# A change to a kernel

A Trainium2 kernel in raw Bass for eight cores. Each change is traced through the code before it is run; then its result is given, and at the end why.

## The inputs

From the reference program:

~~~python
D_MODEL = 1024
BATCH = 4
SEQ = 4096
DEPTH = 1
DA_HEADS = 8
DA_HEAD_DIM = D_MODEL // DA_HEADS // 2
DA_V_DIM = 2 * DA_HEAD_DIM
DA_QK_WIDTH = DA_HEADS * 2 * DA_HEAD_DIM
DA_V_WIDTH = DA_HEADS * DA_V_DIM
Q_BLOCK = 128
ML_HEADS = 4
ML_V_DIM = D_MODEL // ML_HEADS
ML_QK_DIM = ML_V_DIM // 2
ML_QK_WIDTH = ML_HEADS * ML_QK_DIM
ML_V_WIDTH = ML_HEADS * ML_V_DIM
ML_CHUNK = 64
CONV_WIDTH = 4
N_BRANCHES = 2
D_FF = 4 * D_MODEL
EPS = 1e-6
SPLIT_SIZES = (DA_QK_WIDTH, DA_QK_WIDTH, DA_V_WIDTH,
               ML_QK_WIDTH, ML_QK_WIDTH, ML_V_WIDTH, 2 * ML_HEADS, ML_V_WIDTH,
               N_BRANCHES * D_MODEL)
D_IN = int(sum(SPLIT_SIZES))
SPLIT_POINTS = [int(s) for s in np.cumsum(SPLIT_SIZES)[:-1]]
def setup_inputs(seed: int = 0) -> dict:
    key = jax.random.key(seed)
    ks = jax.random.split(key, 20)
    nrm = jax.random.normal
    L = DEPTH
    f_bias = jnp.linspace(3.0, 6.0, ML_HEADS)[None, :] + 0.01 * nrm(ks[3], (L, ML_HEADS))
    i_bias = 0.1 * nrm(ks[4], (L, ML_HEADS))
    return {
        "x": nrm(ks[0], (BATCH, SEQ, D_MODEL), jnp.float32),
        "norm_mix_g": 1.0 + 0.02 * nrm(ks[1], (L, D_MODEL)),
        "w_in": nrm(ks[2], (L, D_MODEL, D_IN)) * D_MODEL ** -0.5,
        "b_gates": jnp.concatenate([i_bias, f_bias], axis=-1),
        "conv_w": nrm(ks[5], (L, CONV_WIDTH, 2 * ML_QK_WIDTH)) * CONV_WIDTH ** -0.5,
        "conv_b": 0.01 * nrm(ks[6], (L, 2 * ML_QK_WIDTH)),
        "lam": 0.1 * nrm(ks[7], (L, 4, DA_HEAD_DIM)),
        "da_norm_g": 1.0 + 0.02 * nrm(ks[8], (L, DA_V_WIDTH)),
        "ml_norm_g": 1.0 + 0.02 * nrm(ks[9], (L, ML_V_WIDTH)),
        "b_merge": 0.01 * nrm(ks[10], (L, N_BRANCHES * D_MODEL)),
        "w_branch_a": nrm(ks[11], (L, DA_V_WIDTH, D_MODEL)) * DA_V_WIDTH ** -0.5,
        "w_branch_m": nrm(ks[12], (L, ML_V_WIDTH, D_MODEL)) * ML_V_WIDTH ** -0.5,
        "w_out": nrm(ks[13], (L, D_MODEL, D_MODEL)) * D_MODEL ** -0.5,
        "norm_mlp_g": 1.0 + 0.02 * nrm(ks[14], (L, D_MODEL)),
        "w_ff1": nrm(ks[15], (L, D_MODEL, D_FF)) * D_MODEL ** -0.5,
        "w_ff2": nrm(ks[16], (L, D_FF, D_MODEL)) * D_FF ** -0.5,
        "norm_final_g": 1.0 + 0.02 * nrm(ks[17], (D_MODEL,)),
    }
~~~

## The kernel

This version passes the check below. Parts that the changes do not touch are left out, as marked.

~~~python
import math
import contextlib
import numpy as np
import concourse.bass as bass
import concourse.mybir as mybir
from concourse.bass_utils import run_bass_kernel_spmd
F32 = mybir.dt.float32
BF16 = mybir.dt.bfloat16
AF = mybir.ActivationFunctionType
ALU = mybir.AluOpType
AX = mybir.AxisListType
S = 4096
D = 1024
NT = 32
NPAIR = 16
# ... lines 16 to 23 left out
    def on(self, inst, k=1):
        inst.then_inc(self.h, k)
        self.n += k
        return self.n
class Arena:
    def __init__(self, big, base, limit):
        self.big = big
        self.off = base
        self.limit = limit
    def take(self, shape, dt):
        n = 1
        for s in shape[1:]:
            n *= s
        esz = 4 if dt == F32 else 2
        nbytes = n * esz
        off = self.off
        self.off += (nbytes + 63) // 64 * 64
        assert self.off <= self.limit, (self.off, self.limit)
        v = self.big[:, off // 2: off // 2 + nbytes // 2]
        if dt == F32:
            v = v.bitcast(F32)
        if len(shape) == 3:
            v = v.rearrange("p (a b) -> p a b", a=shape[1])
        elif len(shape) == 4:
            v = v.rearrange("p (a b c) -> p a b c", a=shape[1], b=shape[2])
        return v
PP_CW = 0
PP_CB = 32
# ... lines 52 to 69 left out
def build():
# ... lines 71 to 82 left out
    kaugd = nc.dram_tensor("kaug", [4, S], F32, kind="ExternalInput").ap()
    qaugd = nc.dram_tensor("qaug", [8, 4, S // 2], F32, kind="ExternalInput").ap()
    out = nc.dram_tensor("out", [S // 2, D], F32, kind="ExternalOutput").ap()
    with contextlib.ExitStack() as es:
        TOT = 205 * 1024
        big = es.enter_context(nc.sbuf_tensor("big", [128, TOT // 2], BF16))
        psum = es.enter_context(nc.psum_tensor("psum", [128, 8, 512], F32))
        emit(nc, big, psum, TOT, xl, w_in, w_a, w_m, w_o, w_1, w_2, vb, ppd, cst, mkd, kaugd, qaugd, out)
    return nc
def emit(nc, big, psum, TOT, xl, w_in, w_a, w_m, w_o, w_1, w_2, vb, ppd, cst, mkd, kaugd, qaugd, out):
    pe, dve, act, pool, sp = nc.tensor, nc.vector, nc.scalar, nc.gpsimd, nc.sync
    def sig(name):
        return Sig(nc, name)
    def bank(i):
        return psum[:, i, :]
# ... lines 98 to 103 left out
    CA = Arena(big, 0, 12800)
# ... lines 105 to 111 left out
    small = CA.take([128, 64], F32)
    gbcA = CA.take([128, 1024], F32)
# ... lines 114 to 116 left out
    R3 = R2 + 32768
    T0 = R3 + 32768
    hT = Arena(big, R1, R2).take([128, 8, S], BF16)
    aT = Arena(big, R2, R3).take([128, 8, S // 2], BF16)
    mT = Arena(big, R3, T0).take([128, 8, S // 2], BF16)
    hT5 = hT.rearrange("p k (q e t) -> p k q e t", q=NPAIR, e=2)
    fe = pp[:, PP_FE:PP_FE + 1]
    fo = pp[:, PP_FO:PP_FO + 1]
    v_self = sig('v_self')
    a_self = sig('a_self')
# ... lines 127 to 132 left out
    TA = Arena(big, T0, TOT)
# ... lines 134 to 147 left out
        cst_sp.on(e.dma_start(out=trif, in_=cst[:, 128:256]), 16)
        cst_sp.on(e.dma_start(out=onesf, in_=cst[:, 256:384]), 16)
        cst_sp.on(e.dma_start(out=pp, in_=ppd), 16)
        cst_sp.on(e.dma_start(out=lamb, in_=vb[:, VB_LAM:VB_LAM + 256].partition_broadcast(128)), 16)
        gA_ld.on(e.dma_start(out=gbcA, in_=vb[:, VB_MIX:VB_MIX + 1024].partition_broadcast(128)), 16)
# ... lines 153 to 158 left out
        cst_id.on(e.dma_start(out=identb, in_=cst[:, 0:128]), 16)
        cst_tr.on(e.dma_start(out=trib, in_=cst[:, 128:256]), 16)
        wif_ld.on(e.dma_start(out=Wif, in_=wslice(C_IF, 8)), 16)
# ... lines 162 to 165 left out
    def norm_act(e):
        e.wait_ge(lam_d.h, 2)
        lam_e.on(e.activation(out=small[:, 3:5], in_=small[:, 0:2], func=AF.Exp))
# ... lines 169 to 171 left out
        for i in range(NT):
# ... lines 173 to 177 left out
            e.wait_ge(a_self.h, c)
            c = a_self.on(e.activation(out=sc0[:, 4 * i + 1:4 * i + 2], in_=sc0[:, 4 * i:4 * i + 1],
                                       func=AF.Ln, scale=1.0 / D, bias=EPS))
            e.wait_ge(a_self.h, c)
# ... lines 182 to 186 left out
    def norm_dve(e):
        e.wait_ge(cst_sp.h, 64)
        v_self.on(e.tensor_tensor(out=lamb[:, 0:64], in0=lamb[:, 0:64], in1=lamb[:, 64:128], op=ALU.mult))
        c = v_self.on(e.tensor_tensor(out=lamb[:, 128:192], in0=lamb[:, 128:192], in1=lamb[:, 192:256], op=ALU.mult))
        e.wait_ge(v_self.h, c)
        lam_d.on(e.tensor_reduce(out=small[:, 0:1], in_=lamb[:, 0:64], axis=AX.X, op=ALU.add))
        lam_d.on(e.tensor_reduce(out=small[:, 1:2], in_=lamb[:, 128:192], axis=AX.X, op=ALU.add))
        e.wait_ge(lam_e.h, 1)
        v_self.on(e.scalar_tensor_tensor(out=small[:, 2:3], in0=small[:, 4:5], scalar=-LAM_INIT, in1=small[:, 3:4],
                                         op0=ALU.add, op1=ALU.subtract))
# ... lines 197 to 203 left out
        for i in range(NT):
# ... lines 205 to 209 left out
            n_hb.on(e.scalar_tensor_tensor(out=hb[i % 2], in0=xin[g % 2][:, tt, :], scalar=sc0[:, 4 * i + 2:4 * i + 3],
                                           in1=gbcA, op0=ALU.mult, op1=ALU.mult))
            if i % 2 == 0 and i >= 2:
                copy_out(i - 2)
        copy_out(NT - 2)
    def norm_pe(e):
        def gate_mm(i):
            for kc in range(8):
                ins = e.matmul(bank(6)[:, i * 8:(i + 1) * 8], lhsT=hT[:, kc, i * 128:(i + 1) * 128], rhs=Wif[:, kc, :],
# ... lines 219 to 221 left out
        for i in range(NT):
# ... lines 223 to 235 left out
        for i in range(NT - 4, NT):
# ... lines 237 to 241 left out
    MA = Arena(big, R2, R3)
    QTm2 = [MA.take([128, S], BF16) for _ in range(2)]
    KTm2 = [MA.take([128, S], BF16) for _ in range(2)]
    TA = Arena(big, T0, TOT)
# ... lines 246 to 250 left out
    W0 = T0 + 40960
    WA = Arena(big, W0, TOT)
# ... lines 253 to 258 left out
    pre = TA.take([128, NT, 8], F32)
    SPt_f = TA.take([128, NT * 4], F32)
    SPp_f = TA.take([128, NT * 4], F32)
    As_f = TA.take([128, NT * 4], F32)
    Ct_f = TA.take([128, NT * 4], F32)
    Gd_f = TA.take([128, NPAIR * 4], F32)
    tmpg_f = TA.take([128, NT * 4], F32)
# ... lines 266 to 271 left out
    Cn = v3(TA.take([128, NT * 4], F32))
# ... lines 273 to 277 left out
    Cbf = [TA.take([128, 258], BF16) for _ in range(2)]
    hpre = [TA.take([128, 256], F32) for _ in range(2)]
    og = [TA.take([128, 256], F32) for _ in range(2)]
    hn = TA.take([128, 256], F32)
    mtok = [TA.take([128, 256], BF16) for _ in range(2)]
# ... lines 283 to 288 stand in the diff
    wv_ld = [sig('wv_ld0'), sig('wv_ld1')]
    wo_ld = [sig('wo_ld0'), sig('wo_ld1')]
    g_mm = sig('g_mm')
    g_pre = sig('g_pre')
    g_sp = sig('g_sp')
# ... lines 294 to 300 left out
    q_h = sig('q_h')
# ... lines 302 to 304 left out
    q_o = sig('q_o')
# ... lines 306 to 317 left out
    m_c = sig('m_c')
    m_hp = sig('m_hp')
    m_rs = sig('m_rs')
    m_t = sig('m_t')
    m_tr = sig('m_tr')
    m_o = sig('m_o')
    def pairs():
        for h in range(4):
            for p in range(NPAIR):
                yield h, p, h * NPAIR + p
    def n_upd(j):
        return j + 1 - (j + 1) // NPAIR
# ... lines 330 to 335 stand in the diff
    def load_qk(e, h):
        for wi, c0 in ((0, C_MQ), (1, C_MK)):
            wqk_ld[h % 2][wi].on(e.dma_start(out=Wqk[h % 2][wi], in_=wslice(c0 + h * 128, 128)), 16)
    def load_vo(e, h):
        wv_ld[h % 2].on(e.dma_start(out=Wv[h % 2], in_=wslice(C_MV + h * 256, 256)), 16)
        wo_ld[h % 2].on(e.dma_start(out=Wo[h % 2], in_=wslice(C_MO + h * 256, 256)), 16)
    def mlstm_pool(e):
        def halo(n):
            h, wi, tb = blk(n)
            tl, up = tail[wi][tb % 2], Uh[n % 3]
            e.wait_ge(q_u.h, n + 1)
            if tb == 0:
                c = h_self.on(e.memset(tl[:, 0], 0.0))
            else:
                c = h_self.on(e.tensor_copy(out=tl[:, 0], in_=tail[wi][(tb - 1) % 2][:, 2]))
            e.wait_ge(h_self.h, c)
            for eo in range(1 + wi):
                prev, cur = (fo, fe) if eo == 0 else (fe, fo)
                h_self.on(e.tensor_scalar(out=htmp, in0=tl[:, 0:2, 1 - eo, :], scalar1=prev, scalar2=None, op0=ALU.mult))
                c = h_self.on(e.tensor_scalar(out=up[:, :, eo, 0:3], in0=tl[:, 1:3, 1 - eo, :], scalar1=cur, scalar2=None, op0=ALU.mult))
                e.wait_ge(h_self.h, c)
                ins = e.tensor_tensor(out=up[:, :, eo, 0:3], in0=up[:, :, eo, 0:3], in1=htmp, op=ALU.add)
                if eo == wi:
                    q_h.on(ins)
# ... lines 360 to 366 left out
        for j in range(64):
# ... lines 368 to 374 left out
            if j == 52:
                e.wait_ge(q_mm.h, 48)
                e.wait_ge(m_v.h, 48)
                load_wd(e, 0)
            if j + LEAD - 1 < 64:
                halo(j + LEAD - 1)
    def mlstm_pe(e):
# ... lines 382 to 386 left out
        def qk_mm(n):
            h, wi, tb = blk(n)
            if tb == 0:
# ... lines 390 to 394 left out
            for kc in range(8):
                ins = e.matmul(bank(2 if n % 2 else 7), lhsT=Wqk[h % 2][wi][:, kc, :], rhs=hT[:, kc, tb * 512:(tb + 1) * 512],
                               start=(kc == 0), stop=(kc == 7))
            q_mm.on(ins)
        def stage_a(h, p, j):
# ... lines 400 to 406 left out
            for jj in range(2):
# ... lines 408 to 412 left out
            if p % 2 == 0:
                e.wait_ge(q_o.h, 16 * h + p + 2)
# ... lines 415 to 435 left out
        def stage_b(h, p, j):
# ... lines 437 to 440 left out
            if j:
                e.wait_ge(m_hp.h, j)
            if p:
                e.wait_ge(m_c.h, n_upd(j - 1))
# ... lines 445 to 456 left out
        def stage_b2(j):
            e.wait_ge(m_t.h, j + 1)
            if j:
                e.wait_ge(m_o.h, j)
# ... lines 461 to 479 left out
    def mlstm_act(e):
        e.wait_ge(g_pre.h, 1)
        c = a_self.on(e.activation(out=tmpg, in_=pre[:, :, 4:8], func=AF.Exp, scale=-1.0))
        e.wait_ge(a_self.h, c)
        g_sp.on(e.activation(out=SPt, in_=tmpg, func=AF.Ln, bias=1.0))
# ... lines 485 to 487 left out
        g_out.on(e.activation(out=As, in_=tmpg, func=AF.Exp))
        g_out.on(e.activation(out=Ct, in_=psB, func=AF.Exp, scale=-1.0, bias=math.log(128.0 ** -0.5)))
        g_out.on(e.activation(out=Gd, in_=psG, func=AF.Exp, scale=-1.0))
        def taps(n):
            h, wi, tb = blk(n)
# ... lines 493 to 496 left out
            if n >= 3:
                e.wait_ge(q_cv.h, n - 2)
                e.wait_ge(q_o.h, n - 2)
            if n >= 4:
                e.wait_ge(q_h.h, n - 1)
            a_self.on(e.copy(out=Uh[n % 3][:, :, 0:ne, 3:131], in_=ps[:, :, 0:ne, :]))
            q_u.on(e.copy(out=tail[wi][tb % 2][:, 1:3], in_=ps[:, :, :, 125:128]))
            q_t.on(e.activation(out=cacc2[n % 3][:, :, 0:ne, :], in_=ps[:, :, 0:ne, :], func=AF.Identity,
                                scale=pp[:, PP_CW + cc * 4 + 3:PP_CW + cc * 4 + 4], bias=pp[:, PP_CB + cc:PP_CB + cc + 1]))
        def exp_qk(n):
            ne = 1 + n % 2
            e.wait_ge(q_cv.h, n + 1)
            if n >= 3:
                e.wait_ge(q_o.h, n - 2)
            sg_ = stt[n % 3][:, :, 0:ne, :]
            c = a_self.on(e.activation(out=sg_, in_=cacc2[n % 3][:, :, 0:ne, :], func=AF.Exp, scale=-1.0))
            e.wait_ge(a_self.h, c)
            c = a_self.on(e.activation(out=sg_, in_=sg_, func=AF.Ln, bias=1.0))
            e.wait_ge(a_self.h, c)
            q_sg.on(e.activation(out=sg_, in_=sg_, func=AF.Exp, scale=-1.0))
        def stage_a(h, p, j):
# ... lines 518 to 522 left out
            for jj in range(2):
                i = 2 * p + jj
                m_va.on(e.activation(out=Va[s][:, jj, 0:256], in_=bank(0)[:, jj * 256:(jj + 1) * 256], func=AF.Copy,
                                     scale=As[:, i, h:h + 1]))
            e.wait_ge(m_og.h, j + 1)
            if j >= 2:
                e.wait_ge(m_t.h, j - 1)
# ... lines 530 to 532 left out
            e.wait_ge(a_self.h, c)
            m_os.on(e.activation(out=og[s], in_=og[s], func=AF.Exp, scale=-1.0))
        def stage_b(h, p, j):
# ... lines 536 to 541 left out
            e.wait_ge(m_hp.h, j + 1)
            c = a_self.on(e.activation(out=junkm, in_=hpre[p % 2], func=AF.Square, accum_out=s_[:, 4:5]))
            e.wait_ge(a_self.h, c)
            c = a_self.on(e.activation(out=s_[:, 5:6], in_=s_[:, 4:5], func=AF.Ln, scale=1.0 / 256, bias=EPS))
            e.wait_ge(a_self.h, c)
            m_rs.on(e.activation(out=s_[:, 6:7], in_=s_[:, 5:6], func=AF.Exp, scale=-0.5))
        def stage_b2(j):
            h, p = j // NPAIR, j % NPAIR
            e.wait_ge(m_tr.h, j + 1)
# ... lines 551 to 570 left out
    def mlstm_dve(e):
        e.wait_ge(g_mm.h, NT)
        e.wait_ge(bg_ld.h, 16)
        g_pre.on(e.tensor_tensor(out=pre, in0=bank(6)[:, 0:256].rearrange("p (i g) -> p i g", g=8),
                                 in1=bg.unsqueeze(1).broadcast_to([128, NT, 8]), op=ALU.add))
        e.wait_ge(g_sp.h, 1)
        g_spd.on(e.tensor_scalar(out=v4(SPp_f)[:, :, 0, :], in0=v4(SPt_f)[:, :, 1, :], scalar1=fe, scalar2=None, op0=ALU.mult))
        g_spd.on(e.tensor_scalar(out=v4(SPp_f)[:, :, 1, :], in0=v4(SPt_f)[:, :, 0, :], scalar1=fo, scalar2=None, op0=ALU.mult))
        g_spd.on(e.tensor_tensor(out=SPs, in0=v4(SPt_f)[:, :, 0, :], in1=v4(SPt_f)[:, :, 1, :], op=ALU.add))
# ... lines 580 to 582 left out
        g_tg.on(e.tensor_tensor(out=tmpg, in0=pre[:, :, 0:4], in1=psB, op=ALU.add))
        def conv_qk(n):
            h, wi, tb = blk(n)
            cc = h if wi == 0 else 4 + h
            e.wait_ge(q_t.h, n + 1)
            e.wait_ge(q_h.h, n + 1)
            ub = Uh[n % 3].rearrange("p q e t -> p (q e) t") if wi else Uh[n % 3][:, :, 0, :]
            ca = cacc2[n % 3].rearrange("p q e t -> p (q e) t") if wi else cacc2[n % 3][:, :, 0, :]
            for t in (2, 1, 0):
                ins = e.scalar_tensor_tensor(out=ca, in0=ub[:, :, t:t + 128], scalar=pp[:, PP_CW + cc * 4 + t:PP_CW + cc * 4 + t + 1],
                                             in1=ca, op0=ALU.mult, op1=ALU.add)
                if t:
                    c = v_self.on(ins)
                    e.wait_ge(v_self.h, c)
                else:
                    q_cv.on(ins)
        def silu_qk(n):
            h, wi, tb = blk(n)
# ... lines 601 to 608 left out
            q_o.on(e.tensor_tensor(out=dst, in0=ca, in1=sg_, op=ALU.mult))
        def stage_a(h, p, j):
# ... lines 611 to 619 left out
            m_mt.on(e.tensor_tensor(out=MTb[s][:, 0, :], in0=bank(1)[:, 256:384], in1=trib, op=ALU.mult))
            m_mt.on(e.tensor_scalar(out=MTb[s][:, 1, :], in0=bank(1)[:, 384:512], scalar1=fe, scalar2=None, op0=ALU.mult))
        def stage_b(h, p, j):
            if p < NPAIR - 1:
                e.wait_ge(m_u.h, n_upd(j))
                if n_upd(j) > 1:
                    e.wait_ge(m_c.h, n_upd(j) - 1)
                if p == 0:
                    m_e.on(e.tensor_copy(out=E[:, 0:257], in_=bank(5)[:, 0:257]))
                else:
                    e.wait_ge(m_e.h, n_upd(j) - 1)
                    m_e.on(e.scalar_tensor_tensor(out=E[:, 0:257], in0=E[:, 0:257], scalar=Gd[:, p - 1, h:h + 1],
                                                  in1=bank(5)[:, 0:257], op0=ALU.mult, op1=ALU.add))
# ... lines 633 to 635 left out
            c = v_self.on(e.tensor_scalar(out=s_[:, 0:1], in0=bank(4)[:, 256:257], scalar1=c_t, scalar2=1.0, op0=ALU.mult, op1=ALU.max))
            e.wait_ge(v_self.h, c)
            c = v_self.on(e.scalar_tensor_tensor(out=s_[:, 1:2], in0=bank(4)[:, 256:257], scalar=Cn[:, 2 * p, h:h + 1], in1=s_[:, 0:1],
                                                 op0=ALU.mult, op1=ALU.max))
            e.wait_ge(v_self.h, c)
            c = v_self.on(e.reciprocal(out=s_[:, 2:3], in_=s_[:, 1:2]))
            e.wait_ge(v_self.h, c)
            c = v_self.on(e.tensor_tensor(out=s_[:, 3:4], in0=s_[:, 2:3], in1=c_t, op=ALU.mult))
            e.wait_ge(v_self.h, c)
            if j >= 2:
                e.wait_ge(m_rs.h, j - 1)
            m_hp.on(e.tensor_scalar(out=hpre[p % 2], in0=bank(4)[:, 0:256], scalar1=s_[:, 3:4], scalar2=None, op0=ALU.mult))
        def stage_c(h, p, j):
            s_ = scm[p % 2]
            e.wait_ge(m_os.h, j + 1)
            e.wait_ge(m_hp.h, j + 1)
            e.wait_ge(m_rs.h, j + 1)
            if j == 0:
                e.wait_ge(gB_ld.h, 16)
            c = v_self.on(e.scalar_tensor_tensor(out=hn, in0=hpre[p % 2], scalar=s_[:, 6:7], in1=gbcB[:, h * 256:(h + 1) * 256],
                                                 op0=ALU.mult, op1=ALU.mult))
            e.wait_ge(v_self.h, c)
            if j >= 2:
                e.wait_ge(m_tr.h, j - 1)
            m_t.on(e.tensor_tensor(out=mtok[p % 2], in0=hn, in1=og[p % 2], op=ALU.mult))
# ... lines 661 to 665 left out
        c = v_self.on(e.tensor_scalar(out=Cn, in0=Ct, scalar1=-1.0, scalar2=None, op0=ALU.mult))
        e.wait_ge(v_self.h, c)
        order = list(pairs())
        stage_a(*order[0])
        for h, p, j in order:
            if j + 1 < 64:
                stage_a(*order[j + 1])
            stage_b(h, p, j)
            if j + LEAD - 1 < 64:
                conv_qk(j + LEAD - 1)
            stage_c(h, p, j)
# ... lines 677 to 687 stand in the diff
    rec = TA.take([128, 2, 4], F32)
    ssq = TA.take([128, 4], F32)
    lnq = TA.take([128, 4], F32)
    rsq = TA.take([128, 4], F32)
    assert TA.off <= W0
    TA = Arena(big, W0, TOT)
    Wd0 = [TA.take([128, 8, 128], BF16) for _ in range(4)]
    Wd1 = [TA.take([128, 8, 128], BF16) for _ in range(3)]
    osb = TA.take([128, 2, 4, 129], F32)
    of0 = TA.take([128, 4, 128], F32)
# ... lines 698 to 708 stand in the diff
    t_e = sig('t_e')
    t_av = sig('t_av')
    t_o = sig('t_o')
    t_sq = sig('t_sq')
    t_rs = sig('t_rs')
    t_ab = sig('t_ab')
# ... lines 715 to 726 stand in the diff
    def load_wm(e, dc):
        srcs = (wslice(C_MG + dc * 128, 128), wslice(C_MG + 1024 + dc * 128, 128), wsq(w_a, dc * 128, 128), wsq(w_m, dc * 128, 128))
        for j in range(4):
# ... lines 730 to 764 stand in the diff
                               start=True, stop=(r < 0))
                if r >= 0:
                    ins = e.matmul(bank(bk)[:, c0:c0 + 128], lhsT=identb, rhs=maskb[:, r % 2, :], start=False, stop=True)
                if r < 0:
                    t_s.on(ins)
                elif a:
                    t_s.on(ins, 2)
        def omm(h, m, i):
            T = 80 * h + 4 * m * (m + 1) + i
            r = i - 8 * m
            u0 = r // 2 if r >= 0 else 0
            if i == 0 and (h or m):
                e.wait_ge(t_o.h, 3 * (4 * h + m))
            if r >= 0:
                e.wait_ge(t_e.h, 2 * T + 2)
            for a in range(2):
# ... lines 781 to 848 stand in the diff
            e.wait_ge(t_sq.h, hm + 1)
            return a_self.on(e.activation(out=lnq, in_=ssq, func=AF.Ln, scale=1.0 / 128, bias=EPS))
        def rms_exp(hm, c):
            e.wait_ge(a_self.h, c)
            if hm:
                e.wait_ge(t_ab.h, 4 * hm)
            t_rs.on(e.activation(out=rsq, in_=lnq, func=AF.Exp, scale=-0.5))
        for h in range(8):
            for m in range(4):
                for i in range(8 * m + 8):
                    T = 80 * h + 4 * m * (m + 1) + i
                    c0 = (i - 8 * m) // 2 * 128 if i >= 8 * m else 0
                    if T >= 3:
                        e.wait_ge(t_av.h, T - 2)
                    if i >= 8 * m:
                        e.wait_ge(t_s.h, 2 * T + 2)
                        t_e.on(e.activation(out=Pb[T % 3][:, :, c0:512], in_=psum[:, 2 * (i % 2):2 * (i % 2) + 2, c0:512], func=AF.Exp,
                                            scale=0.125), 2)
                    else:
# ... lines 868 to 937 stand in the diff
    assert TA.off <= W0
    TA = Arena(big, T0 + 32768, W0)
    sg = [TA.take([128, 512], F32) for _ in range(2)]
    t1 = TA.take([128, 512], F32)
    t2 = TA.take([128, 512], F32)
    TA = Arena(big, W0 + 8192, TOT)
    Wm = [Wd0, [TA.take([128, 8, 128], BF16) for _ in range(4)]]
    Wout = [Arena(big, W0 + 16384 * s, TOT).take([128, 8, 512], BF16) for s in range(2)]
# ... lines 946 to 950 left out
    def merge_pool(e):
        wout_ld[1].on(e.dma_start(out=Wout[1], in_=wsq(w_o, 512, 512)), 16)
        for dc in range(8):
# ... lines 954 to 960 left out
            for m in range(4):
                it = 4 * dc + m
                e.wait_ge(c_t.h, 2 * it + 2)
                c_mg.on(e.tensor_tensor(out=mgT[:, dc, m * 512:(m + 1) * 512], in0=t1, in1=t2, op=ALU.add))
    def merge_pe(e):
        for dc in range(8):
            for m in range(4):
                it = 4 * dc + m
                b0 = 4 * (it % 2)
# ... lines 970 to 975 stand in the diff
                        else:
                            e.wait_ge(c_t.h, 2 * (it - 2) + j - 1)
                    for kc in range(8):
                        if j < 2:
                            rhs = hT5[:, kc, 4 * m:4 * m + 4, 0, :]
                        elif j == 2:
                            rhs = aT[:, kc, m * 512:(m + 1) * 512]
                        else:
                            rhs = mT[:, kc, m * 512:(m + 1) * 512]
                        ins = e.matmul(bank(b0 + j), lhsT=Wm[dc % 2][j][:, kc, :], rhs=rhs, start=(kc == 0), stop=(kc == 7))
                    c_mm.on(ins)
    def merge_act(e):
        for it in range(32):
            dc = it // 4
            for j in range(2):
                e.wait_ge(c_mm.h, 4 * it + j + 1)
                if it >= 1:
                    e.wait_ge(c_t.h, 2 * (it - 1) + j + 1)
                c_sg.on(e.activation(out=sg[j], in_=bank(4 * (it % 2) + j), func=AF.Sigmoid,
                                     bias=pp[:, PP_BM + 8 * j + dc:PP_BM + 8 * j + dc + 1]))
    def merge_dve(e):
        for it in range(32):
            for j, tt in ((0, t1), (1, t2)):
                e.wait_ge(c_mm.h, 4 * it + 2 + j + 1)
                e.wait_ge(c_sg.h, 2 * it + j + 1)
                if it >= 1:
                    e.wait_ge(c_mg.h, it)
                c_t.on(e.tensor_tensor(out=tt, in0=bank(4 * (it % 2) + 2 + j), in1=sg[j], op=ALU.mult))
    TA = Arena(big, T0 + 32768, W0)
    xin2 = [TA.take([128, 1024], F32) for _ in range(2)]
    TA = Arena(big, W0 + 8192, W0 + 16384)
# ... lines 1007 to 1009 left out
    x1 = Arena(big, R1, R2).take([128, NPAIR, 1024], F32)
    hmT = Arena(big, R2, R3).take([128, 8, S // 2], BF16)
    uT = Arena(big, T0, T0 + 32768).take([128, 8, S // 2], BF16)
# ... lines 1013 to 1021 left out
    def outp_sp(e):
        gA_ld.on(e.dma_start(out=gbcA, in_=vb[:, VB_MLP:VB_MLP + 1024].partition_broadcast(128)), 16)
        gB_ld.on(e.dma_start(out=gbcB, in_=vb[:, VB_FIN:VB_FIN + 1024].partition_broadcast(128)), 16)
# ... lines 1025 to 1031 left out
    def outp_pe(e):
# ... lines 1033 to 1042 left out
        def proj(t, half):
            if t == 0:
                e.wait_ge(wout_ld[half].h, 16)
            if t >= 2:
                e.wait_ge(o_x1.h, 2 * (t - 2) + half + 1)
# ... lines 1048 to 1057 left out
    def outp_act(e):
# ... lines 1059 to 1062 left out
        for t in range(NPAIR):
            e.wait_ge(o_x1.h, 2 * t + 2)
            c = a_self.on(e.activation(out=junk4, in_=x1[:, t, :], func=AF.Square, accum_out=scw[:, 4 * t:4 * t + 1]))
            e.wait_ge(a_self.h, c)
            c = a_self.on(e.activation(out=scw[:, 4 * t + 1:4 * t + 2], in_=scw[:, 4 * t:4 * t + 1], func=AF.Ln, scale=1.0 / D, bias=EPS))
            e.wait_ge(a_self.h, c)
# ... lines 1069 to 1072 left out
    def outp_dve(e):
# ... lines 1074 to 1077 left out
        def add(t):
            e.wait_ge(x2_ld[t % 2].h, 16 * (t // 2 + 1))
            for half in range(2):
                e.wait_ge(o_mm[half].h, t + 1)
# ... lines 1082 to 1097 left out
    TA = Arena(big, W0 + 16384, TOT)
    Wf = [Arena(big, o, TOT).take([128, 8, 1024], BF16) for o in (R3, R3 + 16384, W0)]
    outt = [TA.take([128, 1024], F32) for _ in range(2)]
    TA = Arena(big, T0 + 32768, W0)
# ... lines 1102 to 1130 left out
    def mlp_pool(e):
        load_wf(e, 2)
        for g in range(4):
            for j in range(32):
# ... lines 1135 to 1139 left out
                f_sq.on(e.tensor_tensor(out=uT[:, fcl, m * 512:(m + 1) * 512], in0=rl[j4 % 2], in1=rl[j4 % 2], op=ALU.mult))
# ... lines 1141 to 1144 left out
    def mlp_pe(e):
        for g in range(4):
# ... lines 1147 to 1159 left out
            for j in range(32):
                t, half = j // 2, j % 2
# ... lines 1162 to 1164 left out
                for fcl in range(8):
                    ins = e.matmul(bank(4 + j % 4), lhsT=uT[:, fcl, t * 128:(t + 1) * 128], rhs=W2[:, fcl, half * 512:(half + 1) * 512],
                                   start=(fcl == 0), stop=(fcl == 7))
                f_2.on(ins)
    def mlp_act(e):
# ... lines 1170 to 1176 left out
        for t in range(NPAIR):
            e.wait_ge(f_x.h, 96 + 2 * t + 2)
            c = a_self.on(e.activation(out=junk5, in_=x1[:, t, :], func=AF.Square, accum_out=scf[:, 4 * t:4 * t + 1]))
            e.wait_ge(a_self.h, c)
            c = a_self.on(e.activation(out=scf[:, 4 * t + 1:4 * t + 2], in_=scf[:, 4 * t:4 * t + 1], func=AF.Ln, scale=1.0 / D, bias=EPS))
            e.wait_ge(a_self.h, c)
            f_rs.on(e.activation(out=scf[:, 4 * t + 2:4 * t + 3], in_=scf[:, 4 * t + 1:4 * t + 2], func=AF.Exp, scale=-0.5))
    def mlp_dve(e):
        for g in range(4):
            for j in range(32):
                t, half = j // 2, j % 2
                n = 32 * g + j
                xh = x1[:, t, half * 512:(half + 1) * 512]
# ... lines 1190 to 1192 left out
                f_x.on(e.tensor_tensor(out=xh, in0=bank(4 + j % 4), in1=xh, op=ALU.add))
                if g == 3 and half == 1:
# ... lines 1195 to 1200 left out
                    f_o.on(e.scalar_tensor_tensor(out=outt[t % 2], in0=x1[:, t, :], scalar=scf[:, 4 * t + 2:4 * t + 3], in1=gbcB,
                                                  op0=ALU.mult, op1=ALU.mult))
    def phase_end(sigs):
        for s in sigs:
            sp.wait_ge(s.h, s.n)
        bar.n += 1
        sp.sem_inc(bar.h, 1)
    def enter(e):
        e.wait_ge(bar.h, bar.n)
    norm_sp(sp), norm_pool(pool), norm_act(act), norm_dve(dve), norm_pe(pe)
    phase_end([n_cpv, n_cpa, n_hb, n_tr, n_rs, v_self, a_self, cst_sp, cst_id, cst_tr])
# ... lines 1212 to 1218 stand in the diff
    phase_end([t_at, t_ab, t_e, t_av, t_tr, v_self, a_self])
    for e in (pe, dve, act, pool):
        enter(e)
    merge_pool(pool), merge_act(act), merge_dve(dve), merge_pe(pe)
    phase_end([c_mg, c_t, c_sg, c_mm])
    for e in (pe, dve, act, pool):
        enter(e)
    outp_sp(sp), outp_pool(pool), outp_act(act), outp_dve(dve), outp_pe(pe)
    phase_end([o_cpv, o_cpa, o_hm, o_tr, o_rs, o_x1, a_self, x2_ld[0], x2_ld[1], gA_ld, gB_ld])
# ... lines 1228 to 1230 left out
    for s in (out_st[0], out_st[1], f_x, f_o, f_rs, a_self):
        sp.wait_ge(s.h, s.n)
def _tile_perm(c):
    perm = np.zeros(NT, np.int64)
# ... lines 1235 to 1238 left out
def _make_pp(c, conv_w, conv_b, b_merge):
# ... lines 1240 to 1244 left out
    pp[:, PP_CB:PP_CB + 8] = conv_b.reshape(8, 128).T
    pp[:, PP_BM:PP_BM + 16] = b_merge.reshape(16, 128).T
    perm = _tile_perm(c)
    for i in range(NT):
# ... lines 1249 to 1258 left out
def _make_mask(c):
# ... lines 1260 to 1262 left out
    for r in range(8):
        pk, par = r // 2, r % 2
        for u in range(4):
# ... lines 1266 to 1268 left out
            elif pk > u:
# ... lines 1270 to 1276 left out
def _make_aug(c):
# ... lines 1278 to 1281 left out
    qaug = np.zeros((8, 4, S // 2), np.float32)
    for h in range(8):
        sl = 2.0 ** -(h + 1)
        qaug[h, 0] = 512.0 * sl
        qaug[h, 1] = 8.0 * sl
        qaug[h, 2] = -512.0 * sl * (qpos // 64)
        qaug[h, 3] = -8.0 * sl * (qpos % 64)
# ... lines 1289 to 1301 left out
    for core in range(8):
# ... lines 1303 to 1317 left out
    for core in range(8):
# ... lines 1319 to 1324 left out
~~~

## The check

Each version is built for the chip and then run in the instruction-level simulator with its race detector on. The run must end, and the outputs must be finite and agree with the reference within bounds. A version can fail by a data race, a semaphore race, a deadlock, NaN or inf, wrong values, a read of memory that it has not written, or a refusal by the build. The simulator fills memory that was never written with NaN and refuses most reads of bytes that still belong to an earlier tile.

## Change 1, to the kernel above

~~~diff
--- before.py
+++ after.py
@@ -283,6 +283,9 @@
     junkm = TA.take([128, 256], BF16)
     scm = [TA.take([128, 16], F32) for _ in range(2)]
     assert TA.off <= W0
+    mts = nc.dram_tensor("mts", [128, 8, S // 2], BF16, kind="Internal").ap()
+    mt_st = sig('mt_st')
+    mt_ld = sig('mt_ld')
     wif_ld = sig('wif_ld')
     bg_ld = sig('bg_ld')
     wqk_ld = [[sig('wqk_ld%d%d' % (s, w)) for w in range(2)] for s in range(2)]
@@ -330,6 +333,11 @@
     def mlstm_sp(e):
         bg_ld.on(e.dma_start(out=bg, in_=vb[:, VB_BG:VB_BG + 8].partition_broadcast(128)), 16)
         gB_ld.on(e.dma_start(out=gbcB, in_=vb[:, VB_MLG:VB_MLG + 1024].partition_broadcast(128)), 16)
+        for h in range(4):
+            for half in range(2):
+                e.wait_ge(m_o.h, 16 * h + 8 * half + 8)
+                sl = (slice(None), slice(2 * h, 2 * h + 2), slice(1024 * half, 1024 * half + 1024))
+                mt_st.on(e.dma_start(out=mts[sl], in_=mT[sl]), 16)
     LEAD = 6
     def blk(n):
         return n // 16, n % 2, n // 2 % 8
@@ -677,11 +685,12 @@
             if j + LEAD - 2 < 64:
                 silu_qk(j + LEAD - 2)
     TA = Arena(big, T0, TOT)
-    KTa = TA.take([128, S], BF16)
-    KTb = TA.take([128, S], BF16)
-    Vg = TA.take([128, NT, 130], BF16)
-    QTa = TA.take([128, S // 2], BF16)
-    QTb = TA.take([128, S // 2], BF16)
+    SA = Arena(big, R3, T0 + 128)
+    TA = Arena(big, T0 + 128, TOT)
+    def head_set(ar):
+        return (ar.take([128, S], BF16), ar.take([128, S], BF16), ar.take([128, S // 2], BF16), ar.take([128, S // 2], BF16),
+                ar.take([128, NT, 130], BF16))
+    sets = [head_set(SA), head_set(TA)]
     Pb = [TA.take([128, 2, 512], BF16) for _ in range(3)]
     maskb = TA.take([128, 2, 128], BF16)
     abf = TA.take([128, 4, 128], BF16)
@@ -698,11 +707,11 @@
     of1 = TA.take([128, 4, 128], F32)
     Wd = [Wd0, Wd1]
     wm_ld = [[sig('wm_ld%d%d' % (s, j)) for j in range(4)] for s in range(2)]
+    t_z0 = sig('t_z0')
+    t_z1 = sig('t_z1')
     mask_ld = sig('mask_ld')
-    kaug_ld = sig('kaug_ld')
-    qaug_ld = sig('qaug_ld')
+    aug_ld = [sig('aug_ld0'), sig('aug_ld1')]
     wd_ld = [[sig('wd_ld%d%d' % (s, j)) for j in range(3)] for s in range(2)]
-    t_set = sig('t_set')
     t_pj = sig('t_pj')
     t_kv = sig('t_kv')
     t_s = sig('t_s')
@@ -715,12 +724,35 @@
     t_tr = sig('t_tr')
     t_at = sig('t_at')
     PB = [7, 0, 1, 2, 3]
+    POST = {4: -1, 7: 0, 12: 1, 20: 2}
+    GROUP = {}
+    for k in range(24):
+        if k not in POST:
+            GROUP[k] = len(GROUP)
+    CLOSE = {7: 0, 23: 1, 47: 2, 79: 3}
+    def bank7_free(e, h, k):
+        if k < 0:
+            return
+        if k in POST:
+            if 4 * h + POST[k] >= 0:
+                e.wait_ge(t_at.h, 4 * h + POST[k] + 1)
+        elif h < 7:
+            g = GROUP[k]
+            e.wait_ge(t_kv.h, 32 * (h + 1) + (2 * g + 2 if g < 12 else 12 + g + 1))
+    def zero_rows(e, z, s):
+        KTa, KTb, QTa, QTb, Vg = s
+        for rows in (KTa[64:128, :], KTb[0:64, :], QTa[64:128, :], QTb[0:64, :]):
+            c = z.on(e.memset(rows.bitcast(F32), 0.0))
+            e.wait_ge(z.h, c)
+        z.on(e.memset(Vg[:, :, 128:129], 1.0))
     def oreg(a, u):
         if u < 3:
             return bank(4 + a)[:, u * 129:(u + 1) * 129]
         return bank(6)[:, a * 129:(a + 1) * 129]
     def attn_sp(e):
         gA_ld.on(e.dma_start(out=gbcA, in_=vb[:, VB_DAG:VB_DAG + 1024].partition_broadcast(128)), 16)
+        e.wait_ge(t_av.h, 80 * 7)
+        mt_ld.on(e.dma_start(out=mT, in_=mts), 16)
     def load_wd(e, h):
         for j, c0 in enumerate((C_Q, C_K, C_V)):
             wd_ld[h % 2][j].on(e.dma_start(out=Wd[h % 2][j], in_=wslice(c0 + h * 128, 128)), 16)
@@ -730,35 +762,39 @@
             wm_ld[dc % 2][j].on(e.dma_start(out=Wm[dc % 2][j], in_=srcs[j]), 16)
     def attn_pool(e):
         mask_ld.on(e.dma_start(out=maskb, in_=mkd.rearrange("p (r q) -> p r q", r=8)[:, 0:2, 0:128]), 16)
-        e.wait_ge(t_set.h, 4)
-        kaug_ld.on(e.dma_start(out=KTa[64:68, :], in_=kaugd), 16)
-        kaug_ld.on(e.dma_start(out=KTb[0:4, :], in_=kaugd), 16)
-        for h in range(8):
-            if h + 1 < 8:
-                if h >= 1:
-                    e.wait_ge(t_pj.h, 20 * h)
-                load_wd(e, h + 1)
-            if h >= 1:
-                e.wait_ge(t_s.h, 160 * h)
-            qaug_ld.on(e.dma_start(out=QTa[64:68, :], in_=qaugd[h]), 16)
-            qaug_ld.on(e.dma_start(out=QTb[0:4, :], in_=qaugd[h]), 16)
+        def load_aug(h):
+            KTa, KTb, QTa, QTb, Vg = sets[h % 2]
+            if h < 2:
+                aug_ld[h % 2].on(e.dma_start(out=KTa[64:68, :], in_=kaugd), 16)
+                aug_ld[h % 2].on(e.dma_start(out=KTb[0:4, :], in_=kaugd), 16)
+            aug_ld[h % 2].on(e.dma_start(out=QTa[64:68, :], in_=qaugd[h]), 16)
+            aug_ld[h % 2].on(e.dma_start(out=QTb[0:4, :], in_=qaugd[h]), 16)
+        load_wd(e, 1)
+        e.wait_ge(t_z0.h, 4)
+        load_aug(0)
+        zero_rows(e, t_z1, sets[1])
+        e.wait_ge(t_z1.h, 5)
+        load_aug(1)
+        for h in range(1, 7):
+            e.wait_ge(t_pj.h, 20 * h)
+            load_wd(e, h + 1)
+            e.wait_ge(t_s.h, 160 * h)
+            load_aug(h + 1)
         e.wait_ge(t_pj.h, 140)
         load_wm(e, 0)
     def attn_pe(e):
         def post2(hm):
             e.wait_ge(t_ab.h, 4 * hm + 4)
-            if hm % 4 == 3 and hm < 31:
-                e.wait_ge(t_kv.h, 32 * (hm // 4 + 1) + 12)
-            elif hm:
-                e.wait_ge(t_at.h, hm)
             for u in range(4):
                 ins = e.transpose(out=bankb(7)[:, u * 128:(u + 1) * 128], in_=abf[:, u, :], identity=identb)
             t_tr.on(ins)
         def smm(h, m, i):
             r = i - 8 * m
             c0 = r // 2 * 128 if r >= 0 else 0
-            if m == 0 and i < 2:
-                e.wait_ge(t_kv.h, 32 * h + 30 + 2 * i)
+            if m == 0 and i == 0:
+                e.wait_ge(t_kv.h, 32 * (h + 1))
+                e.wait_ge(aug_ld[h % 2].h, 64 + 32 * (h // 2))
+            KTa, KTb, QTa, QTb, Vg = sets[h % 2]
             for a, KTx, QTx in ((0, KTa, QTa), (1, KTb, QTb)):
                 bk = 2 * (i % 2) + a
                 ins = e.matmul(bank(bk)[:, c0:512], lhsT=KTx[:, i * 128:(i + 1) * 128], rhs=QTx[:, m * 512 + c0:(m + 1) * 512],
@@ -781,68 +817,71 @@
                 if r < 0:
                     e.wait_ge(t_e.h, 2 * T + a + 1)
                 for u in range(u0, 4):
-                    ins = e.matmul(oreg(a, u), lhsT=Pb[T % 3][:, a, u * 128:(u + 1) * 128], rhs=Vg[:, i, 0:129],
+                    ins = e.matmul(oreg(a, u), lhsT=Pb[T % 3][:, a, u * 128:(u + 1) * 128], rhs=sets[h % 2][4][:, i, 0:129],
                                    start=(i == 0 and (u == 0 or (u == 3 and a == 0))), stop=(i == 8 * m + 2 * u + 1),
                                    skip_group_check=True)
             t_av.on(ins)
+        def group(h, g, q):
+            w = Wd[h % 2]
+            if g < 12:
+                for kc in range(4 * q, 4 * q + 4):
+                    rhs = hT[:, kc, g * 512:(g + 1) * 512] if g < 8 else hT5[:, kc, 4 * (g - 8):4 * (g - 8) + 4, 0, :]
+                    ins = e.matmul(bank(7), lhsT=w[1 if g < 8 else 0][:, kc, :], rhs=rhs, start=(kc == 0), stop=(kc == 7))
+            else:
+                for jj in (2 * q, 2 * q + 1):
+                    i = 4 * (g - 12) + jj
+                    for kc in range(8):
+                        ins = e.matmul(bank(7)[:, jj * 128:(jj + 1) * 128], lhsT=hT[:, kc, i * 128:(i + 1) * 128],
+                                       rhs=w[2][:, kc, :], start=(kc == 0), stop=(kc == 7))
+            if q:
+                t_pj.on(ins)
+        def slot(h, n):
+            k, ph = n // 3, n % 3
+            if k in POST and ph == 0 and 4 * h + POST[k] >= 0:
+                bank7_free(e, h, k - 1)
+                post2(4 * h + POST[k])
+            if k in GROUP and ph < 2 and h < 7:
+                g = GROUP[k]
+                if ph == 0:
+                    bank7_free(e, h, k - 1)
+                    if g in (0, 8, 12):
+                        e.wait_ge(wd_ld[(h + 1) % 2][{0: 1, 8: 0, 12: 2}[g]].h, 16 * ((h + 1) // 2 + 1))
+                group(h + 1, g, ph)
+        e.wait_ge(wd_ld[0][1].h, 16)
+        for tb in range(8):
+            if tb >= 5:
+                e.wait_ge(t_kv.h, 2 * (tb - 5) + 2)
+            for kc in range(8):
+                ins = e.matmul(bank(PB[tb % 5]), lhsT=Wd[0][1][:, kc, :], rhs=hT[:, kc, tb * 512:(tb + 1) * 512],
+                               start=(kc == 0), stop=(kc == 7))
+            t_pj.on(ins)
+        e.wait_ge(wd_ld[0][0].h, 16)
+        for m in range(4):
+            e.wait_ge(t_kv.h, 2 * (m + 3) + 2)
+            for kc in range(8):
+                ins = e.matmul(bank(PB[(m + 3) % 5]), lhsT=Wd[0][0][:, kc, :], rhs=hT5[:, kc, 4 * m:4 * m + 4, 0, :],
+                               start=(kc == 0), stop=(kc == 7))
+            t_pj.on(ins)
+        e.wait_ge(wd_ld[0][2].h, 16)
+        for i4 in range(8):
+            e.wait_ge(t_kv.h, 16 + 2 * i4 if i4 < 5 else 20 + i4)
+            for jj in range(4):
+                i = 4 * i4 + jj
+                for kc in range(8):
+                    ins = e.matmul(bank(PB[(i4 + 2) % 5])[:, jj * 128:(jj + 1) * 128], lhsT=hT[:, kc, i * 128:(i + 1) * 128],
+                                   rhs=Wd[0][2][:, kc, :], start=(kc == 0), stop=(kc == 7))
+            t_pj.on(ins)
+        e.wait_ge(mask_ld.h, 16)
+        tiles = [(m, i) for m in range(4) for i in range(8 * m + 8)]
+        smm(0, 0, 0)
         for h in range(8):
-            sl = h % 2
-            e.wait_ge(wd_ld[sl][1].h, 16 * (h // 2 + 1))
-            for tb in range(8):
-                bk = PB[tb % 5]
-                if tb >= 5:
-                    e.wait_ge(t_kv.h, 32 * h + 2 * (tb - 5) + 2)
-                elif tb == 0 and h:
-                    e.wait_ge(t_at.h, 4 * h - 1)
-                elif tb == 1 and h:
-                    e.wait_ge(t_e.h, 160 * h)
-                for kc in range(8):
-                    ins = e.matmul(bank(bk), lhsT=Wd[sl][1][:, kc, :], rhs=hT[:, kc, tb * 512:(tb + 1) * 512],
-                                   start=(kc == 0), stop=(kc == 7))
-                t_pj.on(ins)
-            if h:
-                post2(4 * h - 1)
-            e.wait_ge(wd_ld[sl][0].h, 16 * (h // 2 + 1))
-            for m in range(4):
-                bk = PB[(m + 3) % 5]
-                if bk == 7:
-                    if h:
-                        e.wait_ge(t_at.h, 4 * h)
-                    else:
-                        e.wait_ge(t_kv.h, 12)
-                else:
-                    e.wait_ge(t_kv.h, 32 * h + 2 * (m + 3) + 2)
-                for kc in range(8):
-                    ins = e.matmul(bank(bk), lhsT=Wd[sl][0][:, kc, :], rhs=hT5[:, kc, 4 * m:4 * m + 4, 0, :],
-                                   start=(kc == 0), stop=(kc == 7))
-                t_pj.on(ins)
-            e.wait_ge(wd_ld[sl][2].h, 16 * (h // 2 + 1))
-            for i4 in range(8):
-                bk = PB[(i4 + 2) % 5]
-                if i4 == 0:
-                    e.wait_ge(t_kv.h, 32 * h + 16)
-                elif i4 < 5:
-                    e.wait_ge(t_kv.h, 32 * h + 16 + 2 * (i4 - 1) + 2)
-                else:
-                    e.wait_ge(t_kv.h, 32 * h + 24 + i4 - 4)
-                for jj in range(4):
-                    i = 4 * i4 + jj
-                    for kc in range(8):
-                        ins = e.matmul(bank(bk)[:, jj * 128:(jj + 1) * 128], lhsT=hT[:, kc, i * 128:(i + 1) * 128],
-                                       rhs=Wd[sl][2][:, kc, :], start=(kc == 0), stop=(kc == 7))
-                t_pj.on(ins)
-            if h == 0:
-                e.wait_ge(mask_ld.h, 16)
-                e.wait_ge(kaug_ld.h, 32)
-            e.wait_ge(qaug_ld.h, 32 * (h + 1))
-            tiles = [(m, i) for m in range(4) for i in range(8 * m + 8)]
-            smm(h, 0, 0)
             for n, (m, i) in enumerate(tiles):
                 if n + 1 < len(tiles):
                     smm(h, *tiles[n + 1])
+                elif h < 7:
+                    smm(h + 1, 0, 0)
+                slot(h, n)
                 omm(h, m, i)
-                if i == 10 and m:
-                    post2(4 * h + m - 1)
         post2(31)
     def attn_act(e):
         def rms_ln(hm):
@@ -868,70 +907,77 @@
                         for a in range(2):
                             e.wait_ge(t_s.h, 2 * T + a + 1)
                             t_e.on(e.activation(out=Pb[T % 3][:, a, :], in_=bank(2 * (i % 2) + a), func=AF.Exp, scale=0.125))
-                    if m and i == 6:
-                        c = rms_ln(4 * h + m - 1)
-                    if m and i == 7:
-                        rms_exp(4 * h + m - 1, c)
-            rms_exp(4 * h + 3, rms_ln(4 * h + 3))
+                    hm = 4 * h + m - 1
+                    if hm >= 0 and i == 6:
+                        c = rms_ln(hm)
+                    if hm >= 0 and i == 7:
+                        rms_exp(hm, c)
+        rms_exp(31, rms_ln(31))
     def attn_dve(e):
         e.wait_ge(gA_ld.h, 32)
         c = v_self.on(e.tensor_scalar(out=gbcA, in0=gbcA, scalar1=1.0 - LAM_INIT, scalar2=None, op0=ALU.mult))
-        v_self.on(e.memset(Vg[:, :, 128:129], 1.0))
-        t_set.on(e.memset(KTa[64:128, :], 0.0))
-        t_set.on(e.memset(KTb[0:64, :], 0.0))
-        t_set.on(e.memset(QTa[64:128, :], 0.0))
-        t_set.on(e.memset(QTb[0:64, :], 0.0))
+        zero_rows(e, t_z0, sets[0])
         e.wait_ge(v_self.h, c)
         def post2(hm):
             h, m = hm // 4, hm % 4
             e.wait_ge(t_tr.h, hm + 1)
             t_at.on(e.tensor_copy(out=aT[:, h, m * 512:(m + 1) * 512], in_=bankb(7)[:, 0:512]))
+        def kv_copy(h, g, bk):
+            KTa, KTb, QTa, QTb, Vg = sets[h % 2]
+            e.wait_ge(t_pj.h, 20 * h + g + 1)
+            if g < 12:
+                da, db = (KTa, KTb) if g < 8 else (QTa, QTb)
+                cols = slice((g % 8) * 512, (g % 8 + 1) * 512)
+                t_kv.on(e.tensor_copy(out=da[0:64, cols], in_=bank(bk)[0:64, :]))
+                t_kv.on(e.tensor_copy(out=db[64:128, cols], in_=bank(bk)[64:128, :]))
+            else:
+                i4 = g - 12
+                t_kv.on(e.tensor_copy(out=Vg[:, 4 * i4:4 * i4 + 4, 0:128], in_=bank(bk).rearrange("p (j d) -> p j d", j=4)))
+        def close(h, m):
+            hm = 4 * h + m
+            e.wait_ge(t_av.h, 80 * h + 4 * (m + 1) * (m + 2))
+            t_o.on(e.tensor_copy(out=osb[:, 0, 0:3, :], in_=bank(4)[:, 0:387].rearrange("p (u d) -> p u d", u=3)))
+            t_o.on(e.tensor_copy(out=osb[:, 1, 0:3, :], in_=bank(5)[:, 0:387].rearrange("p (u d) -> p u d", u=3)))
+            c = t_o.on(e.tensor_copy(out=osb[:, :, 3, :], in_=bank(6)[:, 0:258].rearrange("p (a d) -> p a d", a=2)))
+            e.wait_ge(t_o.h, c)
+            c = v_self.on(e.reciprocal(out=rec, in_=osb[:, :, :, 128]))
+            e.wait_ge(v_self.h, c)
+            c = v_self.on(e.tensor_scalar(out=rec[:, 1, :], in0=rec[:, 1, :], scalar1=small[:, 2:3], scalar2=None, op0=ALU.mult))
+            v_self.on(e.tensor_tensor(out=of0, in0=osb[:, 0, :, 0:128], in1=rec[:, 0, :].unsqueeze(2).broadcast_to([128, 4, 128]),
+                                      op=ALU.mult))
+            e.wait_ge(v_self.h, c)
+            c = v_self.on(e.tensor_tensor(out=of1, in0=osb[:, 1, :, 0:128], in1=rec[:, 1, :].unsqueeze(2).broadcast_to([128, 4, 128]),
+                                          op=ALU.mult))
+            e.wait_ge(v_self.h, c)
+            c = v_self.on(e.tensor_tensor(out=of0, in0=of0, in1=of1, op=ALU.add))
+            e.wait_ge(v_self.h, c)
+            c = v_self.on(e.tensor_tensor(out=of1, in0=of0, in1=of0, op=ALU.mult))
+            e.wait_ge(v_self.h, c)
+            t_sq.on(e.tensor_reduce(out=ssq, in_=of1, axis=AX.X, op=ALU.add))
+        def scale(hm):
+            h = hm // 4
+            e.wait_ge(t_rs.h, hm + 1)
+            if hm:
+                e.wait_ge(t_tr.h, hm)
+            for u in range(4):
+                t_ab.on(e.scalar_tensor_tensor(out=abf[:, u, :], in0=of0[:, u, :], scalar=rsq[:, u:u + 1],
+                                               in1=gbcA[:, h * 128:(h + 1) * 128], op0=ALU.mult, op1=ALU.mult))
+        for g in range(20):
+            kv_copy(0, g, PB[g % 5] if g < 8 else PB[(g - 5) % 5] if g < 12 else PB[(g - 10) % 5])
         for h in range(8):
-            for tb in range(8):
-                bk = PB[tb % 5]
-                e.wait_ge(t_pj.h, 20 * h + tb + 1)
-                t_kv.on(e.tensor_copy(out=KTa[0:64, tb * 512:(tb + 1) * 512], in_=bank(bk)[0:64, :]))
-                t_kv.on(e.tensor_copy(out=KTb[64:128, tb * 512:(tb + 1) * 512], in_=bank(bk)[64:128, :]))
-            if h:
-                post2(4 * h - 1)
-            for m in range(4):
-                bk = PB[(m + 3) % 5]
-                e.wait_ge(t_pj.h, 20 * h + 8 + m + 1)
-                t_kv.on(e.tensor_copy(out=QTa[0:64, m * 512:(m + 1) * 512], in_=bank(bk)[0:64, :]))
-                t_kv.on(e.tensor_copy(out=QTb[64:128, m * 512:(m + 1) * 512], in_=bank(bk)[64:128, :]))
-            for i4 in range(8):
-                bk = PB[(i4 + 2) % 5]
-                e.wait_ge(t_pj.h, 20 * h + 12 + i4 + 1)
-                t_kv.on(e.tensor_copy(out=Vg[:, 4 * i4:4 * i4 + 4, 0:128], in_=bank(bk).rearrange("p (j d) -> p j d", j=4)))
-            for m in range(4):
-                hm = 4 * h + m
-                if m:
-                    post2(hm - 1)
-                e.wait_ge(t_av.h, 80 * h + 4 * (m + 1) * (m + 2))
-                t_o.on(e.tensor_copy(out=osb[:, 0, 0:3, :], in_=bank(4)[:, 0:387].rearrange("p (u d) -> p u d", u=3)))
-                t_o.on(e.tensor_copy(out=osb[:, 1, 0:3, :], in_=bank(5)[:, 0:387].rearrange("p (u d) -> p u d", u=3)))
-                c = t_o.on(e.tensor_copy(out=osb[:, :, 3, :], in_=bank(6)[:, 0:258].rearrange("p (a d) -> p a d", a=2)))
-                e.wait_ge(t_o.h, c)
-                c = v_self.on(e.reciprocal(out=rec, in_=osb[:, :, :, 128]))
-                e.wait_ge(v_self.h, c)
-                c = v_self.on(e.tensor_scalar(out=rec[:, 1, :], in0=rec[:, 1, :], scalar1=small[:, 2:3], scalar2=None, op0=ALU.mult))
-                v_self.on(e.tensor_tensor(out=of0, in0=osb[:, 0, :, 0:128], in1=rec[:, 0, :].unsqueeze(2).broadcast_to([128, 4, 128]),
-                                          op=ALU.mult))
-                e.wait_ge(v_self.h, c)
-                c = v_self.on(e.tensor_tensor(out=of1, in0=osb[:, 1, :, 0:128], in1=rec[:, 1, :].unsqueeze(2).broadcast_to([128, 4, 128]),
-                                              op=ALU.mult))
-                e.wait_ge(v_self.h, c)
-                c = v_self.on(e.tensor_tensor(out=of0, in0=of0, in1=of1, op=ALU.add))
-                e.wait_ge(v_self.h, c)
-                c = v_self.on(e.tensor_tensor(out=of1, in0=of0, in1=of0, op=ALU.mult))
-                e.wait_ge(v_self.h, c)
-                t_sq.on(e.tensor_reduce(out=ssq, in_=of1, axis=AX.X, op=ALU.add))
-                e.wait_ge(t_rs.h, hm + 1)
-                if hm:
-                    e.wait_ge(t_tr.h, hm)
-                for u in range(4):
-                    t_ab.on(e.scalar_tensor_tensor(out=abf[:, u, :], in0=of0[:, u, :], scalar=rsq[:, u:u + 1],
-                                                   in1=gbcA[:, h * 128:(h + 1) * 128], op0=ALU.mult, op1=ALU.mult))
+            for n in range(80):
+                k, ph = n // 3, n % 3
+                if n in (8, 16, 32, 56):
+                    hm = 4 * h + {8: -1, 16: 0, 32: 1, 56: 2}[n]
+                    if hm >= 0:
+                        scale(hm)
+                if k in POST and ph == 0 and 4 * h + POST[k] >= 0:
+                    post2(4 * h + POST[k])
+                if k in GROUP and ph == 1 and h < 7:
+                    kv_copy(h + 1, GROUP[k], 7)
+                if n in CLOSE:
+                    close(h, CLOSE[n])
+        scale(31)
         post2(31)
     TA = Arena(big, T0, TOT)
     mgT = TA.take([128, 8, S // 2], BF16)
@@ -970,6 +1016,8 @@
                 for j in range(4):
                     if m == 0:
                         e.wait_ge(wm_ld[dc % 2][j].h, 16 * (dc // 2 + 1))
+                    if it == 0 and j == 3:
+                        e.wait_ge(mt_ld.h, 16)
                     if it >= 2:
                         if j < 2:
                             e.wait_ge(c_sg.h, 2 * (it - 2) + j + 1)
@@ -1212,7 +1260,7 @@
     for e in (pe, dve, act, pool):
         enter(e)
     mlstm_sp(sp), mlstm_pool(pool), mlstm_act(act), mlstm_dve(dve), mlstm_pe(pe)
-    phase_end([m_o, m_t, m_rs, m_c, q_o, v_self, a_self, m_tr, m_hp, q_h])
+    phase_end([m_o, m_t, m_rs, m_c, q_o, v_self, a_self, m_tr, m_hp, q_h, mt_st])
     for e in (pe, dve, act, pool):
         enter(e)
     attn_sp(sp), attn_pool(pool), attn_act(act), attn_dve(dve), attn_pe(pe)
~~~

### Trace

Step 1. Hunks in order.
- After `scm`: Internal DRAM tensor `mts`, signals `mt_st`, `mt_ld`.
- `mlstm_sp`: eight stores of `mT` to `mts`, waiting on `m_o`.
- Arena: two head sets (`SA` over R3, `TA` at T0+128).
- Signals: `t_z0`, `t_z1`, `aug_ld` in; `t_set`, `kaug_ld`, `qaug_ld` out.
- `POST`, `GROUP`, `CLOSE`, `bank7_free`, `zero_rows`; `attn_sp` reloads `mT`.
- `attn_pool`: `load_aug`, new waits.
- `attn_pe`: next head's projections interleaved through bank 7 by `slot`.
- `attn_act`: RMS work runs across heads.
- `attn_dve`: matching schedule.
- `merge_pe`: waits `mt_ld`; `phase_end` gains `mt_st`.

Step 2. Space. One head set is 8192+8192+4096+4096+8320 = 32896 bytes. `SA` spans R3 to T0+128, 32768+128 = 32896: exact. In `TA`: 128+32896 = 33024; `Pb` 6144 gives 39168; `maskb` 39680; `abf` 40704; `rec`, `ssq`, `lnq`, `rsq` at 64 each give 40960. W0 is T0+40960, so `assert TA.off <= W0` holds exactly.

Step 3. `mT` spill. Does each store follow its data? PE's `e.wait_ge(m_o.h, j)` shows one increment per pair; a half holds 8 pairs of 128 columns, and 16h+8·half+8 covers them. The ACT line that increments `m_o` is left out. `phase_end` waits for `mt_st` at 128 before the barrier, so set 0 cannot overwrite `mT` early. The reload waits for `t_av` 560, the end of head 6, the last user of set 0; the Trainium skill's tensor page says matmuls complete in program order, so head 6's score reads are over too. Merge waits `mt_ld` at `j == 3`.

Step 4. Constant rows. Set 0: DVE memsets raise `t_z0` to 4, then Pool issues `load_aug(0)`. Set 1: Pool waits `t_z1` 5. `aug_ld` reaches 64 after the first four DMAs, then grows by 32 per head on that set; `64 + 32 * (h // 2)` matches. `load_aug(h+1)` waits `t_s` 160h, the end of scores of head h-1, which used that set. `load_wd(h+1)` waits `t_pj` 20h, the end of head h-1's projections from that slot. `load_wm` at 140 follows head 6's projections from `Wd0`. The ones column of set 0's `Vg` precedes every `kv_copy` on DVE's FIFO, and PE waits for `t_kv` 32.

Step 5. Head 0 prologue. At m=0 bank `PB[3]` was used by tb=3; the wait is 2·3+2 = 8. At i4=0 bank `PB[2]` was last used by tb=7; the wait is 16. At i4=5 the last user is g=12, count 25, and 20+5 = 25. The DVE bank formula gives `PB[3]` at g=8 and `PB[2]` at g=12, the same banks.

Step 6. Deadlock question. Per head, `close` at n=7 needs `omm` 7; PE's `omm` at n=8 needs that `close`. `scale` at n=8 needs ACT after i=7 of m=0, whose scores PE issues during n=6. PE's `post2` at n=12 needs that `scale`. The other triples (n=15/16/21, 31/32/36, 55/56/60) have the same shape. Bank 7 waits refer to copies placed earlier in DVE's order. No cycle appears.

Step 7. Bank 7 reuse. `GROUP` maps k=0..3 to 0..3, k=5 to 4, k=6 to 5, k=8..11 to 6..9, k=13..19 to 10..16 and k=21..23 to 17..19. For h=0, k=1: `bank7_free(0, 0)` waits `t_kv` 32+2 = 34, correct. For k=3 the wait is 32+2·2+2 = 38, group 2 copied.

Step 8. For h≥1 at k=4, `post2(4h-1)` is preceded by `bank7_free(h, 3)`, waiting for group 3's copies. At k=5 `bank7_free(h, 4)` waits `t_at` 4h. Both are sound.

Step 9. What happens for h=0 at k=4? `slot` requires `4 * h + POST[k] >= 0`; 0-1 is negative, so neither `bank7_free(0, 3)` nor `post2` runs. At k=5, n=15, `bank7_free(e, h, k - 1)` gets k=4. The branch `if k in POST:` is taken, its inner test `4 * h + POST[k] >= 0` fails, and the `elif` is never reached. Group 4 adds no weight wait, as g is not in (0, 8, 12). So `matmul(bank(7), ...)` starts without waiting for `t_kv` 40, the two copies of group 3.

Step 10. Does another line order them? Group 3's second half is issued at n=10, raising `t_pj` to 24; DVE reads bank 7 in `kv_copy(1, 3, 7)` at its own n=10, after `close(0, 0)` at n=7. PE waits from n=10 to n=15: `smm` waits only at `m == 0 and i == 0`; `omm` waits on `t_o` only at i=0, that is n=8, served by the `close` before that copy; the others are `t_e`. ACT's exponentials wait on `t_s` and `t_av`, both from PE; its `rms_ln(0)` at n=14 waits on `t_sq` 1, also from that earlier `close`, and is issued after the exponential that PE needs. No chain reaches DVE's group 3 copies.

Step 11. The copies read bank 7 on partitions 0–63 and 64–127, while group 4's first matmul overwrites the whole bank with `start=True`. DVE may still be in `close(0, 0)` when PE goes on, so no time margin is an ordering. The Trainium skill's PSUM page asks for a guard by bank × quadrant between TensorE writes and VectorE reads and says the hardware does not stall. If group 4 comes early, part of head 1's K is also wrong.

Step 12. Remaining bank 7 cases. At k=0 `bank7_free` returns for -1, but `smm(h, 0, 0)` already waited `t_kv` 32(h+1). For h=7 the group waits vanish, yet each `post2(hm)` waits `t_ab` from `scale(hm)`, which follows the previous `t_at` copy on DVE. At k=8, 13, 21 `t_at` is waited for. Count for g=12: 12+12+1 = 25, right. Only h=0, k=5 is open.

Step 13. Forecast: one unordered pair is certain in the code on every schedule, whatever the actual delays: PE's write of bank 7 for group 4 against DVE's reads for group 3, in head 0. Space, deadlock and uninitialised reads close, so the race detector should report this first.

Verdict before the run: it fails with a data race (chance of passing: 7 in 100).

### Result

The version failed with a data race.

~~~text
PsumBankConflict: PSUM bank conflict (core 0): PE WRITE(psum) and the earlier DVE READ(psum) both use PSUM bank 7, partitions 0-31, and nothing orders them: the earlier instruction is DVE instruction #1142 and engine PE is only synchronized with DVE instructions through #1134.
Prior Instruction I-13211 : DVE TensorCopy out=[dt.bfloat16@big_set+73536:[[104960, 64], [1, 512]]] in=[dt.float32@psum_set+3584:[[4096, 64], [1, 512]]]  update:S[t_kv]++1
Current Instruction I-14927 :  PE Matmult out=[dt.float32@psum_set+3584:[[4096, 128], [1, 512]]] in=[dt.bfloat16@big_set+8448:[[104960, 128], [1, 512]], dt.bfloat16@big_set+97536:[[104960, 128], [1, 128]]] start_tensor_calc=True stop_tensor_calc=False tile_size=(128, 128) tile_position=(0, 0) 
~~~

## Why change 1 failed

Another version passed the same check. Against the failing version:

~~~diff
--- before.py
+++ after.py
@@ -736,6 +736,8 @@
         if k in POST:
             if 4 * h + POST[k] >= 0:
                 e.wait_ge(t_at.h, 4 * h + POST[k] + 1)
+            else:
+                bank7_free(e, h, k - 1)
         elif h < 7:
             g = GROUP[k]
             e.wait_ge(t_kv.h, 32 * (h + 1) + (2 * g + 2 if g < 12 else 12 + g + 1))
@@ -908,9 +910,9 @@
                             e.wait_ge(t_s.h, 2 * T + a + 1)
                             t_e.on(e.activation(out=Pb[T % 3][:, a, :], in_=bank(2 * (i % 2) + a), func=AF.Exp, scale=0.125))
                     hm = 4 * h + m - 1
-                    if hm >= 0 and i == 6:
+                    if hm >= 0 and i == 4:
                         c = rms_ln(hm)
-                    if hm >= 0 and i == 7:
+                    if hm >= 0 and i == 5:
                         rms_exp(hm, c)
         rms_exp(31, rms_ln(31))
     def attn_dve(e):
@@ -967,8 +969,8 @@
         for h in range(8):
             for n in range(80):
                 k, ph = n // 3, n % 3
-                if n in (8, 16, 32, 56):
-                    hm = 4 * h + {8: -1, 16: 0, 32: 1, 56: 2}[n]
+                if n in (7, 16, 32, 56):
+                    hm = 4 * h + {7: -1, 16: 0, 32: 1, 56: 2}[n]
                     if hm >= 0:
                         scale(hm)
                 if k in POST and ph == 0 and 4 * h + POST[k] >= 0:
~~~

In head 0 at k=4, `slot` skips both `bank7_free(e, h, k - 1)` and `post2`, since `4 * h + POST[k]` is -1. At k=5 it calls `bank7_free` with k=4. `if k in POST:` is taken, its inner test fails, and the `elif` is not reached, so no wait is issued. PE's group 4 matmul (`start=(kc == 0)`) can then enter bank 7 before DVE's `kv_copy(1, 3, 7)` has read it.

The operands confirm the pair. The copy's destination lies 1536 columns into set 1's `KTa`, which is group 3. The matmul's `hT` operand starts at column 2048, which is group 4.

The latest DVE instruction that a PE wait reaches before group 4 is the third `t_o` copy, through `t_o` 3 at n=8, likely #1134; the wait for `t_kv` 38 at n=9 is met by an earlier DVE instruction. Seven further instructions of `close` follow, making the copy #1142. The rule comes from the code and the message: no semaphore chain reaches that copy.

The added `else: bank7_free(e, h, k - 1)` falls through to k=3 and waits for `t_kv` 40, both copies of group 3. This is a cure.

The Trainium skill's PSUM page says the hardware neither arbitrates nor stalls on such a TensorE-write/VectorE-read overlap and that colliding reads return wrong data, so on a chip part of head 1's K could come out wrong if PE runs ahead (not run).

The trace in hindsight. The forecast was right. Steps 9 and 10 decided it: the empty wait at k=5, then no chain to group 3's copies. Step 8 says too much: `bank7_free(h, 3)` waits for group 3's copies only for h from 1 to 6, since the `elif h < 7` issues no wait at h=7, the case that step 12 covers.

The result settles step 10's doubt about another chain. Step 3 rested partly on a left-out `m_o` line.

The trace missed a second fault (not run). For h≥1, `close(h, 0)` at n=7 overwrites `of0` before `scale(4h-1)` reads it at n=8, so the last 512 columns of `aT` would come out wrong for heads 0 to 6, seven blocks in all. Step 6 tested that order only for deadlock. The passing version does not have it: `scale` moves to n=7, and it stands before `CLOSE` in the loop body.

To carry over. When one bank is time-shared through a slot table, run the first head, where a slot is skipped, and check that the next user still waits for the last real reader. When a consumer moves across an iteration boundary, check that its buffer is not rewritten first.
